# A change to a kernel

A Trainium2 kernel in raw Bass. Each change is traced through the code before it is run; then its result is given, and at the end why.

## The inputs

From the reference program:

~~~python
D_MODEL = 1024
BATCH = 1
SEQ = 512
DEPTH = 1
ATTN_HEADS = 8
ATTN_HEAD_DIM = 64
ATTN_V_DIM = 2 * ATTN_HEAD_DIM
ATTN_QBLOCK = 128
LAMBDA_BASE = 0.8
LAMBDA_SCALE = 0.6
LAMBDA_DECAY = 0.3
NUM_BUCKETS = 32
MAX_DISTANCE = 128
SSM_EXPAND = 2
D_INNER = SSM_EXPAND * D_MODEL
SSM_HEAD_DIM = 64
SSM_HEADS = D_INNER // SSM_HEAD_DIM
SSM_GROUPS = 8
SSM_HEADS_PER_GROUP = SSM_HEADS // SSM_GROUPS
D_STATE = 128
CONV_WIDTH = 4
SSM_CHUNK = 128
CONV_DIM = D_INNER + 2 * SSM_GROUPS * D_STATE
N_BRANCHES = 2
N_EXPERTS = 32
TOP_K = 4
D_EXPERT = D_MODEL
SWIGLU_LIMIT = 7.0
SWIGLU_ALPHA = 1.702
MOE_BLOCK = 128
RMS_EPS = 1e-6
SSM_EPS = 1e-5
Q_COLS = ATTN_HEADS * 2 * ATTN_HEAD_DIM
K_COLS = ATTN_HEADS * 2 * ATTN_HEAD_DIM
V_COLS = ATTN_HEADS * ATTN_V_DIM
Z_COLS = D_INNER
XBC_COLS = CONV_DIM
DT_COLS = SSM_HEADS
GATE_COLS = N_BRANCHES * D_MODEL
IN_COLS = Q_COLS + K_COLS + V_COLS + Z_COLS + XBC_COLS + DT_COLS + GATE_COLS
~~~

The reference program's inputs, by name, type and shape:

~~~text
x: float32 [1, 512, 1024]
g_mix: float32 [1, 1024]
w_in: float32 [1, 1024, 11296]
q_norm_g: float32 [1, 64]
k_norm_g: float32 [1, 64]
lambda_q1: float32 [1, 64]
lambda_k1: float32 [1, 64]
lambda_q2: float32 [1, 64]
lambda_k2: float32 [1, 64]
attn_sub_g: float32 [1, 128]
rel_bias: float32 [32, 8]
w_attn_o: float32 [1, 1024, 1024]
conv_w: float32 [1, 4, 4096]
conv_b: float32 [1, 4096]
dt_bias: float32 [1, 32]
a_log: float32 [1, 32]
d_skip: float32 [1, 32]
ssm_norm_g: float32 [1, 2048]
w_ssm_o: float32 [1, 2048, 1024]
w_out: float32 [1, 1024, 1024]
g_ffn: float32 [1, 1024]
w_router: float32 [1, 1024, 32]
b_router: float32 [1, 32]
w1: float32 [1, 32, 1024, 2048]
b1: float32 [1, 32, 2048]
w2: float32 [1, 32, 1024, 1024]
b2: float32 [1, 32, 1024]
~~~

## The kernel

This version passes the check below. Parts that the changes do not touch are left out, as marked.

~~~python
import math
from contextlib import ExitStack
import numpy as np
import concourse.bass as bass
from concourse import mybir
F32 = mybir.dt.float32
F32R = mybir.dt.float32r
I32 = mybir.dt.int32
U32 = mybir.dt.uint32
ALU = mybir.AluOpType
ACT = mybir.ActivationFunctionType
AX = mybir.AxisListType.X
P = 128
D = 1024
T = 512
KT = D // P
NT = T // P
# ... lines 18 to 25 left out
MRAW, MSPLIT = 3, 3
TILE_PIECES = 5
GRAW, GSPLIT = 2, 2
# ... lines 29 to 43 left out
E = 32
TOPK = 4
CAP, CS = 128, 64
# ... lines 47 to 50 left out
NB = E + NOV + 1
# ... lines 52 to 55 left out
PLACE = {"S": [("S", n) if m == 1 else ("B", n) for m, n in STEP],
         "B": [("B", 4 + n) if m == 1 else ("S", KT + n) for m, n in STEP]}
RAW, RAW_OV, SPLIT = 8, 6, 3
# ... lines 59 to 72 left out
W = 2 * D
# ... lines 74 to 100 left out
    def __init__(self, sem, per_step=1, unit=1, base=0):
        self.sem, self.per_step, self.unit = sem, per_step, unit
        self.first = base + (1 if unit == 1 else 0)
    def at(self, step, k):
        assert k > 0 or self.first or not isinstance(step, int) or step > 0
        return step * (self.per_step * self.unit) + (k * self.unit + self.first)
# ... lines 107 to 109 left out
class Again:
    def __init__(self, sem, base):
        self.sem, self.base = sem, base
    def at(self, n):
        return self.base + n
class Chain:
    def __init__(self, sem, per_step=0):
        self.sem, self.per_step, self.base, self.n = sem, per_step, 0, 0
# ... lines 118 to 120 left out
    def link(self, ins):
        self.n += 1
        ins.then_inc(self.sem, 1)
        at = self.base + self.n
        self.eng.wait_ge(self.sem, at if self.step is None else self.step * self.per_step + at)
    def end(self, steps=1):
        if self.step is not None:
            assert self.n == self.per_step, ("links per step", self.n, self.per_step)
        self.base += self.n * steps
        self.n = 0
class Arena:
    def __init__(self, tensor, size):
        self.t, self.size, self.at = tensor, size, 0
    def reset(self, at=0):
        self.at = at
# ... lines 136 to 152 left out
def decoder_layer(nc, x, small, consts, onehot_rows, gffn, rel_bias, par, w_mix, w_dt, w_tail, w_rt, w1, w2, b12,
                  tok_ids, pads, out):
    with ExitStack() as ctx:
        def sb(name, shape, dt=F32):
            return ctx.enter_context(nc.sbuf_tensor(name, shape, dt))
# ... lines 158 to 161 left out
        h2_rows = nc.dram_tensor("h2_rows", (T, D), F32, kind="Internal").ap()
# ... lines 163 to 170 left out
        bank = [ctx.enter_context(nc.psum_tensor(f"bank{b}", [P, 512], F32)) for b in range(8)]
# ... lines 172 to 176 left out
        keep = sb("keep", [P, 23552])
# ... lines 178 to 185 left out
        def cn(name, a=0, n=None):
            o, w = CONST[name]
            return cst[:, o + a:o + (w if n is None else a + n)]
        ident, tri, after, ones, block_ones = cn("ident"), cn("tri"), cn("after"), cn("ones"), cn("block")
# ... lines 190 to 254 left out
        dt_ready, dt_read, a_ready, cums_ready, decays_ready = (
            sem("dt_ready"), sem("dt_read"), sem("a_ready"), sem("cums_ready"), sem("decays_ready"))
        acum_ready, acum_out = Again(dt_read, 2), rows_in[0]
        dist_ready, dist_read, dist_out, lam_ready = sem("dist_ready"), sem("dist_read"), sem("dist_out"), sem("lam_ready")
# ... lines 259 to 281 left out
        dve_step, act_step = Chain(sem("dve_step")), Chain(sem("act_step"))
# ... lines 283 to 289 left out
        gffn_in, wrt_in, b12_in = Again(ident_in, 16), Again(wdt_in, 16), Again(small_in, 16)
        res_ready, wout_used, x1_ready = sem("res_ready"), sem("wout_used"), sem("x1_ready")
        x1T_ready, x1T_read, rstd_ready = Again(hT_banks, 2 * NT), Again(hT_read, 2 * NT), Again(rms_ready, NT)
        gw_ready, x1g_ready, h2_ready = Again(hlo_ready, NT), Again(hhi_ready, 2 * NT), Again(h_ready, NT)
        h2_out = [sem(f"h2_out{t}") for t in range(2)]
        logit_ready, mask_ready, pos_ready = sem("logit_ready"), sem("mask_ready"), sem("pos_ready")
        hot_ready, hot_used, table_ready, slots_ready = (sem("hot_ready"), sem("hot_used"), Again(dtp_ready, 1),
                                                         Again(dtp_read, 1))
        iota_ready, route_consts = Chain(sem("iota_ready")), sem("route_consts")
        total_ready, count_ready, order_ready, rank_ready, blocks_ready = (
# ... lines 300 to 306 left out
        hi_ready, lo_ready, b_used, s_used = sem("hi_ready"), sem("lo_ready"), sem("b_used"), sem("s_used")
        gather_b, gather_s = sig("gather_b", 1, 16), sig("gather_s", 1, 16)
        tx_ready, xh_ready, xl_ready = sig("tx_ready", 2), sig("xh_ready", 2), sig("xl_ready", 2)
        ta_ready, ah_ready, al_ready = sig("ta_ready", 2), sig("ah_ready", 2), sig("al_ready", 2)
        sl_ready, u_ready, act_ready, yrow_ready = (sig("sl_ready", 2), sig("u_ready", 2), sig("act_ready", 2),
                                                    sig("yrow_ready", 2))
        txs_ready, xsm_ready, tas_ready, as_ready = sig("txs_ready"), sig("xsm_ready"), sig("tas_ready"), sig("as_ready")
# ... lines 314 to 319 stand in the diff
        fin_in = [Again(x_in[t], 32) for t in range(NT)]
        cols_ready, hot_last = sem("cols_ready"), sem("hot_last")
# ... lines 322 to 325 left out
        mixT = keep[:, 0:12288].rearrange("p (a n) -> p a n", a=3 * KT)
# ... lines 327 to 330 left out
        wout_in = (Again(piece_in[0].sem, (HEADS * PIECES // MRAW + 2) * 16),
                   Again(piece_in[1].sem, (HEADS * PIECES // MRAW + 1) * 16),
                   Again(piece_in[2].sem, (HEADS * PIECES // MRAW + 1) * 16))
# ... lines 334 to 343 left out
        first = [big[:, 6 * W + n * W:7 * W + n * W] for n in range(SPLIT)]
        x1_buf = keep[:, 0:4096].rearrange("p (a n) -> p a n", a=NT)
        h2_buf = keep[:, 5632:7680].rearrange("p (a n) -> p a n", a=2)
# ... lines 347 to 349 left out
        gffn_sb, wrt_sb, onehot = lasting.take(D), lasting.take(KT, E), lasting.take(NT * TOPK, E)
        mv, mif, place, wgt, wsum, cnt, rank = (lasting.take(NT, 8), lasting.take(NT, TOPK), lasting.take(NT * TOPK),
# ... lines 352 to 354 left out
        NID = CAP + NT * TOPK + 1
        slot_no, entry1, row1 = yn[:, 0:CAP], yn[:, CAP:NID - 1], yn[:, NID - 1:NID]
        key_row0, key_col0, e_col = yn[:, NID:NID + E], yn[0:E, NID + E:NID + E + 1], yn[0:E, NID + E + 1:NID + E + 2]
        rt = Arena(keep, 9856)
        rt.reset(8704)
        slot_hot, lg = rt.take(2, TOPK * CAP), rt.take(NT, E)
        rt = Arena(keep, 11776)
        rt.reset(10240)
        id_hot, picked = rt.take(2, TOPK * E), rt.take(TOPK, E)
        iota_i, mask, before, total = rt.take(NID).bitcast(I32), rt.take(NT, E), rt.take(NT, E), rt.take(E)
        key_row, key_col, less, more_, place_hot = (rt.take(E), rt.take(1)[0:E], rt.take(E)[0:E], rt.take(E)[0:E],
# ... lines 366 to 379 left out
        mi = sb("mi", [P, NT, 8], U32)
        share = sb("share", [P, NT * TOPK])
        slots, rows = sb("slots", [CAP, NB], I32), sb("rows", [CAP, NB], I32)
        row_half, y_half_row, small_row = (sb(name, [P, E], I32) for name in ("row_half", "y_half_row", "small_row"))
        blk_exp = sb("blk_exp", [P, NB + 1], I32)
        ex = Arena(keep, 12288)
        ex.reset(5632)
# ... lines 387 to 392 stand in the diff
        w_lo = parts("w_lo", [P, SPLIT, W], big_base, 6 * W)
        x_hi, x_lo = parts("x_hi", [P, KT, P], keep_base, 12288), parts("x_lo", [P, KT, P], keep_base, 12288 + D)
        a_hi, a_lo = parts("a_hi", [P, KT, P], keep_base, 12288 + 2 * D), parts("a_lo", [P, KT, P], keep_base, 12288 + 3 * D)
        bias_hl = parts("bias_hl", [P, D + 512], keep_base, 4096)
        pick_b, pick_s = parts("pick_b", [P, P], keep_base, 17920), parts("pick_s", [P, P], keep_base, 17920 + P)
        small_mem = Arena(keep, 20480)
# ... lines 399 to 413 left out
        bias_ready = sem("bias_ready")
        x_rows = x.rearrange("a s d -> (a s) d")
        with nc.Block() as block:
# ... lines 417 to 495 left out
            def _(pool):
                prime(pool, seg_ready, xs_ready, gidx_ready, sidx_ready, pickb_ready, picks_ready, *spare_used[0:2])
                pool.wait_ge(decays_ready, 3)
                with pool.Fori(0, HEADS) as i:
# ... lines 500 to 502 left out
                    def make_seg(u):
                        pool.wait_ge(rows_in[u % 2].sem, rows_in[u % 2].at(i, u // 2 + 1))
                        of = seg_of[u % 2].rearrange("p k (h c) -> p k h c", h=2)
# ... lines 506 to 755 left out
            def _(dve):
# ... lines 757 to 777 left out
                def low(t):
                    r = (slice(None), slice(None), slice(t * P, (t + 1) * P))
                    dve.wait_ge(hhi_ready, 2 * (t + 1))
                    dve.tensor_tensor(h_lo[r], hT[r], h_hi[r].bitcast(F32), ALU.subtract).then_inc(hlo_ready, 1)
# ... lines 782 to 989 left out
            def _(pe):
# ... lines 991 to 1038 left out
                def project(j, n, k0=0, k1=KT):
# ... lines 1040 to 1042 left out
                    hi, lo = wm_hi[n % MSPLIT], wm_lo[n % MSPLIT]
# ... lines 1044 to 1067 left out
                def body(i, more):
                    def project_vz(t):
                        free_proj(i, 6 + t)
                        pe.wait_ge(plo_ready.sem, plo_ready.at(i, PIECES))
                        hi, lo = (w[:].rearrange("p (a b) -> p a b", a=KT) for w in (vz_hi, vz_lo))
# ... lines 1073 to 1229 left out
            def _(sp):
# ... lines 1231 to 1248 left out
                for t in range(NT):
                    if t:
                        sp.wait_ge(glo_ready.sem, glo_ready.at(0, N + 7 - t))
                    sp.dma_start(x1_buf[:, t], x_rows[t * P:(t + 1) * P, :]).then_inc(x_in[t], 16)
# ... lines 1253 to 1257 left out
                sp.dma_start(gffn_sb, gffn).then_inc(gffn_in.sem, 16)
                for n in range(SPLIT):
                    sp.dma_start(first[n], w1[0, n]).then_inc(first_in[n].sem, 16)
                sp.wait_ge(y_filled, 16 * HEADS)
                sp.wait_ge(glo_ready.sem, glo_ready.at(0, N + KT))
                for n in range(2):
                    r = slice(2 * E * n, 2 * E * n + E)
                    sp.dma_start(b12_raw[r, :].rearrange("e (a n) -> e a n", a=3), b12.rearrange(
                        "e (a h n) -> e a h n", a=3, h=2)[:, :, n, :]).then_inc(b12_in.sem, 16)
                sp.wait_ge(bias_ready, 2)
                sp.dma_start(raw[6], w1[0, 6]).then_inc(raw_in[6], 16)
                for n in (3, 4, 5):
                    sp.wait_ge(wout_used, n - 2)
# ... lines 1271 to 1276 stand in the diff
                def load(s, m, n, e):
                    if m == 1:
# ... lines 1279 to 1285 left out
                def freed(j, kind, p):
                    q = place_of(j, kind, p) - RAW
                    if q < 0 and isinstance(j, int) and j == 0:
                        if KT + q >= SPLIT:
                            sp.wait_ge(lo_ready, KT + q + 1)
# ... lines 1291 to 1300 left out
                    of, i = PLACE[before[0]][before[1]]
                    if before[0] == "B" and isinstance(n, int) and n == NPAIR:
                        of, i = "S", KT + before[1]
                    if of == "B":
                        sp.wait_ge(lo_ready, b_unit(n, i) + 1)
# ... lines 1306 to 1366 left out
            def _(pe):
                def piece(i, m, to, x, start, stop):
                    pe.wait_ge(glo_ready.sem, glo_ready.at(i, piece_count(i, m)))
                    hi, lo = g_hi[m % GSPLIT], g_lo[m % GSPLIT]
# ... lines 1371 to 1397 left out
                def residual(t, between):
# ... lines 1399 to 1415 left out
                    for k in range(KT):
# ... lines 1417 to 1424 left out
                        if k == KT - 1:
# ... lines 1426 to 1433 stand in the diff
                        for k in range(4):
                            c = (4 * half + k) * P
                            ins = pe.transpose(bank[4 + half][:, k * P:(k + 1) * P], x1_buf[:, t, c:c + P], ident)
                        ins.then_inc(x1T_ready.sem, 1)
# ... lines 1438 to 1445 left out
                def positions(t):
                    pe.wait_ge(mask_ready, t + 1)
                    to = bank[6][:, (NT + t) * E:(NT + t + 1) * E]
                    if t:
                        pe.matmul(to, ones, mask[:, 0] if t == 1 else before[:, t], start=True, stop=False)
                    pe.matmul(to, tri, mask[:, t], start=(t == 0), stop=True).then_inc(pos_ready, 1)
# ... lines 1452 to 1460 stand in the diff
                        turn(t)
                    elif k == 3:
# ... lines 1463 to 1484 stand in the diff
                        if not isinstance(b, int) or b > 0:
                            pe.wait_ge(al_ready.sem, al_ready.at(b - 1, half + 1))
                        for k in range(4):
                            c = (4 * half + k) * P
                            ins = pe.transpose(bank[6 + half][:, k * CAP:(k + 1) * CAP], xg[:, c:c + P],
                                               ident[0:CAP, 0:CAP])
                        ins.then_inc(tx_ready.sem, 1)
# ... lines 1492 to 1495 left out
                def turn_act_b(b, small):
                    for half in range(2):
# ... lines 1498 to 1500 left out
                        for k in range(4):
                            ins = pe.transpose(bank[6 + half][:, k * CAP:(k + 1) * CAP],
                                               act_rows[:, down_rows(4 * half + k)], ident[0:CAP, 0:CAP])
                        ins.then_inc(ta_ready.sem, 1)
                def turn_act_s(b, more):
                    pe.wait_ge(acts_ready.sem, acts_ready.at(b, 1))
                    if more:
                        pe.wait_ge(xl_ready.sem, xl_ready.at(b + 1, 2))
# ... lines 1509 to 1522 stand in the diff
                    for c in range(2):
                        pe.matmul(bank[2 * c][:], pick_s[:], bias_hl[:, c * 512:(c + 1) * 512], start=True, stop=False)
                def bias2_b(b):
                    pe.wait_ge(al_ready.sem, al_ready.at(b, 2))
                    for c in range(2):
                        r = slice(2 * E * c, 2 * E * (c + 1))
                        ins = pe.matmul(bank[4 + c][:], pick_b[r], bias_hl[r, D:D + 512], start=True, stop=False)
# ... lines 1530 to 1534 left out
                def gate_up_b(u, s, n, first=False):
                    pe.wait_ge(lo_ready, u + 1)
                    if first and n % 4 == 0:
                        pe.wait_ge(xh_ready.sem, xh_ready.at(0, n // 4 + 1))
                    hi, lo = x_hi[:, n], x_lo[:, n]
                    for x_part, w_part in ((hi, w_hi), (hi, w_lo), (lo, w_hi)):
                        if first and n % 4 == 0 and x_part is lo:
                            pe.wait_ge(xl_ready.sem, xl_ready.at(0, n // 4 + 1))
# ... lines 1543 to 1546 left out
                def down_b(u, s, n):
                    pe.wait_ge(lo_ready, u + 1)
                    for k in (2 * n, 2 * n + 1):
                        hi, lo = a_hi[:, k], a_lo[:, k]
# ... lines 1551 to 1570 left out
                def unit(j, kind, p):
                    m, n = STEP[p]
                    of, i = PLACE[kind][p]
# ... lines 1574 to 1606 left out
                        unit(j, "B", p)
                    turn_act_b(j + 1, True)
# ... lines 1609 to 1617 stand in the diff
                turn_x_s(0)
                turn_act_b(0, True)
# ... lines 1620 to 1670 left out
                def head_ov():
                    pe.wait_ge(part_ready, NADD)
                    for t in range(NT):
                        pe.wait_ge(ovhot_ready, t + 1)
                        for k in range(TOPK):
                            ins = pe.matmul(bank[7][0:CAP, 0:NOV + 1], ov_hot[:, k], ovid_hot[:, k],
# ... lines 1677 to 1684 stand in the diff
                    act.wait_ge(proj_done.sem, proj_done.at(HEADS, len(GATES)))
                    act.wait_ge(graw_in[m % GRAW].sem, graw_in[m % GRAW].at(i, landed_raw(i, m)))
                    act.activation(g_hi[m % GSPLIT][:].rearrange("p a b -> p (a b)"), graw[:, m % GRAW],
                                   ACT.Copy).then_inc(ghi_ready.sem, 1)
                def split_out(k, used):
                    of, landed_, n = wout_raw(k)
                    act.wait_ge(gpiece_used.sem, gpiece_used.at(0, used))
                    act.wait_ge(landed_.sem, n)
                    act.activation(wout_hi[k][:], of, ACT.Copy).then_inc(ghi_ready.sem, 1)
                def ahead(i, m):
# ... lines 1695 to 1700 left out
                    act.activation(g_hi[n % GSPLIT][:].rearrange("p a b -> p (a b)"), graw[:, n % GRAW],
                                   ACT.Copy).then_inc(ghi_ready.sem, 1)
                def split_mix(a, b):
                    for n in MIX_ORDER[a:b]:
                        act.activation(mix_hi[:, 2 * n:2 * n + 2], mixT[:, 2 * n:2 * n + 2], ACT.Copy).then_inc(
# ... lines 1706 to 1712 left out
                def body(i):
                    for j in range(2):
                        m = j * TILE_PIECES
                        for g in range(2):
                            act.wait_ge(attn_out_read.sem if g == 0 else ssm_out_read.sem,
                                        (attn_out_read if g == 0 else ssm_out_read).at(i, j))
                            if isinstance(i, int) and i == 0:
                                of = (spare_b, y_b)[g] if j == 0 else bank[g]
# ... lines 1721 to 1734 left out
                        act.activation(merged_hi[r].rearrange("p a b -> p (a b)"),
                                       mergedT[r].rearrange("p a b -> p (a b)"), ACT.Copy).then_inc(mhi_ready.sem, 1)
# ... lines 1737 to 1746 left out
                for t in range(NT):
# ... lines 1748 to 1753 left out
                    act.wait_ge(x1g_ready.sem, x1g_ready.at(t + 1))
                    h2 = h2_buf[:, t % 2]
                    act.activation(h2, h2, ACT.Copy, scale=ms).then_inc(h2_ready.sem, 1)
                    act.wait_ge(h2_ready.sem, h2_ready.at(t + 1))
                    act.dma_start(h2_rows[t * P:(t + 1) * P, :], h2).then_inc(h2_out[t % 2], 16)
                    if t == 1:
                        act.wait_ge(bias_scaled, 4)
                        for r in (0, 2 * E):
                            act.activation(bias_hl[r:r + E, :], b12_raw[r:r + E, :], ACT.Copy).then_inc(bias_hi_ready, 1)
                ch.end()
                def split_at(u, s, r, count):
                    act.wait_ge(raw_in[r], count * 16)
                    if not isinstance(u, int) or u >= SPLIT:
                        act.wait_ge(b_used, u - SPLIT + 1)
                    act.activation(w_hi[:, s], raw[r], ACT.Copy).then_inc(hi_ready, 1)
                def split(j, kind, p):
                    of, i = PLACE[kind][p]
                    assert of == "B"
                    split_at(b_unit(j, i), (KT + i) % SPLIT, slot_of(j, kind, p), landed(j, kind, p))
# ... lines 1773 to 1780 stand in the diff
                def silu_b(b):
                    act.wait_ge(b_used, b * 12 + KT)
# ... lines 1783 to 1789 left out
                def take_act_b(b):
                    for half in range(2):
                        act.wait_ge(ta_ready.sem, ta_ready.at(b, half + 1))
                        act.activation(a_hi[:, 4 * half:4 * half + 4, 0:CAP], turned(half), ACT.Copy).then_inc(
                            ah_ready.sem, 1)
                def take_act_s(b):
                    act.wait_ge(tas_ready.sem, tas_ready.at(b, 1))
                    act.activation(a_s.rearrange("p a b -> p (a b)"), bank[7][:], ACT.Copy).then_inc(as_ready.sem, 1)
                def take_y_b(b, stored):
# ... lines 1799 to 1801 left out
                    for c in range(2):
                        act.activation(y_rows[:, c * 512:(c + 1) * 512], bank[4 + c][0:CAP], ACT.Copy).then_inc(
                            yrow_ready.sem, 1)
                def take_y_s(b):
# ... lines 1806 to 1808 left out
                    act.activation(y_s, bank[4][:], ACT.Copy).then_inc(yrows_ready.sem, 1)
# ... lines 1810 to 1830 left out
                    step_s(j, True)
                    step_b(j)
# ... lines 1833 to 1841 stand in the diff
                take_x_s(0)
                pairs(act, body, True, False)
# ... lines 1844 to 1862 left out
            def _(dve):
                def split(i, m):
                    dve.wait_ge(ghi_ready.sem, ghi_ready.at(i, piece_count(i, m)))
                    if isinstance(i, int) and i * GSTEP + m >= KT * TILE_PIECES:
                        k = i * GSTEP + m - KT * TILE_PIECES
                        hi, lo = wout_hi[k][:], wout_lo[k][:]
                    else:
                        hi, lo = (w[m % GSPLIT][:].rearrange("p a b -> p (a b)") for w in (g_hi, g_lo))
                    of = wout_raw(m)[0] if isinstance(i, int) and i == KT // 2 else graw[:, m % GRAW]
                    dve.tensor_tensor(lo, of, hi.bitcast(F32), ALU.subtract).then_inc(glo_ready.sem, 1)
# ... lines 1873 to 1883 left out
                def body(i):
                    for j in range(2):
# ... lines 1886 to 1908 left out
                        dve.tensor_tensor(merged_lo[r].rearrange("p a b -> p (a b)"), merged,
                                          merged_hi[r].rearrange("p a b -> p (a b)").bitcast(F32),
                                          ALU.subtract).then_inc(mlo_ready.sem, 1)
# ... lines 1912 to 1920 left out
                iota_e = cn("iota_e")
                mif16 = mif.rearrange("p t k -> p (t k)")
                def residual(t):
                    dve.wait_ge(x_in[t], 32)
                    for half in range(2):
                        dve.wait_ge(res_ready, t + 1 + (half if t == NT - 1 else 0))
# ... lines 1927 to 1934 stand in the diff
                        dve.tensor_copy(x1T[:, 4 * half:4 * half + 4],
                                        bank[4 + half][:].rearrange("p (a b) -> p a b", a=4)).then_inc(x1T_read.sem, 1)
                def choose(t):
                    n = slice(TOPK * t, TOPK * (t + 1))
# ... lines 1939 to 1948 left out
                    dve.tensor_reduce(mask[:, t], onehot[:, n].rearrange("p k e -> p e k"), AX, ALU.add).then_inc(
# ... lines 1950 to 1953 left out
                    elif t:
                        dve.tensor_tensor(total, before[:, t], mask[:, t], ALU.add).then_inc(total_ready.sem, 1)
                def find_places(t):
                    n = slice(TOPK * t, TOPK * (t + 1))
                    if t >= 2:
                        dve.wait_ge(hot_used, t - 1)
# ... lines 1960 to 1965 stand in the diff
                    dve.tensor_tensor(slot_hot[:, t % 2].rearrange("p (k s) -> p k s", k=TOPK), bcast_mid(slot_no, TOPK),
                                      bcast_inner(place[:, n], CAP), ALU.is_equal).then_inc(hot_ready, 1)
                def table_out(of, c, done):
                    ch.link(dve.tensor_scalar(blank[:, 0:of.shape[1]], of, 0.0, EMPTY, ALU.is_equal, ALU.mult))
                    ch.link(dve.scalar_tensor_tensor(out=slots[:, c], in0=of, scalar=-1.0, in1=blank[:, 0:of.shape[1]],
                                                     op0=ALU.add, op1=ALU.add))
                    dve.tensor_scalar(rows[:, c], slots[:, c], 2, None, ALU.logical_shift_right).then_inc(done, 1)
# ... lines 1973 to 1979 left out
                for r in (0, 2 * E):
                    b1_up, b2_raw = b12_raw[r:r + E, 512:D], b12_raw[r:r + E, D:D + 512]
                    dve.tensor_scalar(b1_up, b1_up, 1.0, None, ALU.add).then_inc(bias_scaled, 1)
# ... lines 1983 to 1989 stand in the diff
                        for n, r in enumerate((0, 2 * E)):
                            dve.wait_ge(bias_hi_ready, 1 + n)
# ... lines 1992 to 2006 stand in the diff
                                                 op1=ALU.add))
                dve.tensor_scalar(place_hot, iota_e[0:E], block_col, None, ALU.is_equal).then_inc(order_ready.sem, 1)
                dve.tensor_tensor(wgt, mv[:, :, 0:TOPK], mv[:, :, 0:1].to_broadcast([P, NT, TOPK]),
                                  ALU.subtract).then_inc(wgt_ready, 1)
# ... lines 2011 to 2022 stand in the diff
                def split(j, kind, p):
# ... lines 2024 to 2037 stand in the diff
                    dve.wait_ge(b_used, b * 12 + KT)
# ... lines 2039 to 2068 left out
                def add_spread(n):
# ... lines 2070 to 2072 left out
                    dve.tensor_tensor(x1_buf[:, t, c], bank[SPREAD[n]][:], x1_buf[:, t, c], ALU.add).then_inc(part_ready, 1)
# ... lines 2074 to 2104 left out
                def last_places():
                    ch.start(dve)
                    dve.wait_ge(wexp_ready, 1)
                    dve.wait_ge(blocks_ready.sem, blocks_ready.at(1))
# ... lines 2109 to 2130 left out
                    ch.link(dve.tensor_tensor(ce, cnt, shift, ALU.add))
                    ch.link(dve.tensor_scalar(ov, ce, float(CAP), None, ALU.is_gt))
                    for j in range(2, MAXQ + 1):
                        ch.link(dve.scalar_tensor_tensor(out=ov, in0=ce, scalar=float(j * CAP), in1=ov, op0=ALU.is_gt,
                                                         op1=ALU.add))
                    ch.link(dve.tensor_reduce(many_f, ov, AX, ALU.add))
# ... lines 2137 to 2148 stand in the diff
                for kind, n in ADD_ORDER:
                    if kind == "C":
# ... lines 2151 to 2224 left out
            def _(pool):
# ... lines 2226 to 2231 left out
                def gather(n, b, table, at, idx, dst, src, ready, done):
                    if isinstance(at, int):
                        idx = table[:, at:at + 1]
                        pool.sem_inc(ready.sem, 1)
                    else:
                        pool.tensor_copy(idx, table[:, bass.ds(at, 1)]).then_inc(ready.sem, 1)
                        pool.wait_ge(ready.sem, ready.at(b, 1))
                    carry_waits(n, b)
                    pool.indirect_dma_start(dst, None, src, bass.IndirectOffsetOnAxis(ap=idx, axis=0),
                                            bounds_check=src.shape[0] - 1, oob_is_err=False).then_inc(done.sem, 16)
# ... lines 2242 to 2256 left out
                def gather_big(b, at):
                    if not isinstance(b, int) or b > 0:
                        pool.wait_ge(tx_ready.sem, tx_ready.at(b - 1, 2))
                    gather(0, b, rows, at, g_idx[:, 0:1], xg, h2_rows, gidx_ready, gather_b)
# ... lines 2261 to 2264 left out
                def pick_big(b, e):
                    if not isinstance(b, int) or b > 0:
                        pool.wait_ge(b_used, b * 12 - 3)
                    pool.tensor_copy(pick_b[:, 0:CAP], pick_rows[:, bass.ds(e, 1)].to_broadcast(
                        [P, CAP])).then_inc(pickb_ready.sem, 1)
# ... lines 2270 to 2293 left out
                pool.tensor_scalar(key_row0, cn("iota_e"), -1.0, None, ALU.mult)
                pool.tensor_scalar(e_col, row1[0:E], -1.0, None, ALU.add)
                ch.link(pool.tensor_scalar(key_col0, row1[0:E], -1.0, 1.0, ALU.mult, ALU.add))
                pool.memset(key_col0[0:1], float(4 * T * E))
                pool.memset(spare[:], 0.0)
# ... lines 2299 to 2315 stand in the diff
                gather_small(0, e_small)
                pick_small(0, e_small)
                gather_big(1, expert(2))
                pairs(pool, body, True, True)
                e_big, e_small, e_done = expert(2 * NPAIR), expert(2 * NPAIR + 1), expert(2 * NPAIR - 1)
                pool.wait_ge(tx_ready.sem, tx_ready.at(NPAIR, 2))
# ... lines 2322 to 2425 left out
~~~

## The check

Each version is built for the chip and then run in the instruction-level simulator with its race detector on. The run must end, and the outputs must be finite and agree with the reference within bounds. A version can fail by a data race, a semaphore race, a deadlock, NaN or inf, wrong values, a read of memory that it has not written, or a refusal by the build. The simulator fills memory that was never written with NaN and refuses most reads of bytes that still belong to an earlier tile.

## Change 1, to the kernel above

~~~diff
--- before.py
+++ after.py
@@ -314,6 +314,7 @@
         sls_ready, us_ready, acts_ready, yrows_ready = (sig("sls_ready"), sig("us_ready"), sig("acts_ready"),
                                                         sig("yrows_ready"))
         yout_b, yout_s = sig("yout_b", 1, 16), sig("yout_s", 1, 16)
+        rows_first, hotf_ready = Again(lam_ready, 2), Again(decays_ready, 3)
         gidx_ready, sidx_ready, pickb_ready, picks_ready = (sig("gidx_ready"), sig("sidx_ready"), sig("pickb_ready"),
                                                             sig("picks_ready"))
         bias_scaled, bias_hi_ready, rows_out = sem("bias_scaled"), sem("bias_hi_ready"), sem("rows_out")
@@ -387,6 +388,7 @@
         xg, act_rows, y_rows = (ex.take(D)[0:CAP] for _ in range(3))
         u_buf, s_buf = act_rows.rearrange("p (c n) -> p c n", c=2), ex.take(2, 512)[0:CAP]
         xg_s = ex.take(D)[:, 0:512]
+        xg_first, hot_first, place_first = keep[0:CAP, 20480:20480 + D], slot_hot[:, 0, 0:CAP], sb("place_first", [P, 1])
         act_s, y_s, s_s = (ex.take(512) for _ in range(3))
         fin = big[:, 0:NT * TOPK * D].rearrange("p (n d) -> p n d", n=NT * TOPK)
         w_hi = parts("w_hi", [P, SPLIT, W], big_base, 9 * W)
@@ -1271,6 +1273,7 @@
                     sp.dma_start(raw[n], w1[0, n]).then_inc(raw_in[n], 16)
                 sp.wait_ge(wout_used, 6)
                 sp.wait_ge(res_ready, NT + 1)
+                sp.wait_ge(tx_ready.sem, tx_ready.at(0, 2))
                 sp.dma_start(raw[7], w1[0, 7]).then_inc(raw_in[7], 16)
                 def expert(b):
                     return sp.value_load(blk_exp[0:1, bass.ds(b, 1)], min_val=0, max_val=E - 1)
@@ -1426,8 +1429,8 @@
                             ins.then_inc(res_ready, 1)
                         if between:
                             between(t - 1, k)
-                def turn(t):
-                    for half in range(2):
+                def turn(t, halves=(0, 1)):
+                    for half in halves:
                         pe.wait_ge(x1_ready, 2 * t + half + 1)
                         if t:
                             pe.wait_ge(x1T_read.sem, x1T_read.at(2 * (t - 1) + half + 1))
@@ -1452,9 +1455,10 @@
                 def fill_table(t):
                     pe.wait_ge(hot_ready, t + 1)
                     for k in range(TOPK):
-                        ins = pe.matmul(bank[7][0:CAP, 0:E], slot_hot[:, t % 2, k * CAP:(k + 1) * CAP],
-                                        id_hot[:, t % 2, k * E:(k + 1) * E], start=(t == 0 and k == 0),
-                                        stop=(t == NT - 1 and k == TOPK - 1))
+                        ins = pe.matmul(bank[7][0:CAP, E:2 * E] if t == NT - 1 else bank[7][0:CAP, 0:E],
+                                        slot_hot[:, t % 2, k * CAP:(k + 1) * CAP],
+                                        id_hot[:, t % 2, k * E:(k + 1) * E], start=(t in (0, NT - 1) and k == 0),
+                                        stop=(t >= NT - 2 and k == TOPK - 1))
                     ins.then_inc(hot_used if t < NT - 1 else table_ready.sem, 1)
                 def route(t, k):
                     if k == 1:
@@ -1463,22 +1467,51 @@
                         logits(t)
                     elif k == 5:
                         positions(t)
-                    elif k == 7:
+                    elif k == 7 and t < NT - 2:
                         fill_table(t)
+                def bias1_b(b, of=(0, 1, 2, 3)):
+                    if not isinstance(b, int) or b > 0:
+                        pe.wait_ge(xl_ready.sem, xl_ready.at(b, 2))
+                    pe.wait_ge(pickb_ready.sem, pickb_ready.at(b, 1))
+                    for c in of:
+                        r = slice(2 * E * (c % 2), 2 * E * (c % 2 + 1))
+                        pe.matmul(bank[c][:], pick_b[r], bias_hl[r, (c // 2) * 512:(c // 2 + 1) * 512], start=True,
+                                  stop=False)
+                def first_rows():
+                    pe.wait_ge(h2_ready.sem, h2_ready.at(NT))
+                    pe.wait_ge(hotf_ready.sem, hotf_ready.at(1))
+                    for half in range(2):
+                        for k in range(4):
+                            c = (4 * half + k) * P
+                            pe.matmul(bank[4 + half][:, k * CAP:(k + 1) * CAP], h2_buf[:, (NT - 1) % 2, c:c + P],
+                                      hot_first, start=k == 0, stop=False)
+                    pe.wait_ge(gather_b.sem, gather_b.at(0, 1))
+                    for half in range(2):
+                        for k in range(4):
+                            c = (4 * half + k) * P
+                            ins = pe.matmul(bank[4 + half][:, k * CAP:(k + 1) * CAP], xg_first[:, c:c + P],
+                                            ident[0:CAP, 0:CAP], start=False, stop=k == 3)
+                        ins.then_inc(tx_ready.sem, 1)
                 residual(0, None)
                 for t in range(1, NT):
                     residual(t, route)
-                turn(NT - 1)
+                turn(NT - 1, (0,))
+                fill_table(NT - 2)
+                turn(NT - 1, (1,))
                 logits(NT - 1)
+                pe.wait_ge(bias_ready, 2)
+                bias1_b(0, (2, 3))
                 positions(NT - 1)
                 pe.wait_ge(total_ready.sem, total_ready.at(1))
-                pe.matmul(bank[4][:, 0:E], ones, total, start=True, stop=True)
-                pe.matmul(bank[4][0:E, 64:65], total, cn("ones", 0, 1), start=True, stop=True).then_inc(count_ready.sem, 1)
+                pe.matmul(bank[0][:, 0:E], ones, total, start=True, stop=True)
+                pe.matmul(bank[0][0:E, 64:65], total, cn("ones", 0, 1), start=True, stop=True).then_inc(count_ready.sem, 1)
+                first_rows()
                 fill_table(NT - 1)
                 pe.wait_ge(order_ready.sem, order_ready.at(1))
-                pe.matmul(bank[4][:, 128:128 + E], cn("ones")[0:E], less, start=True, stop=True)
-                pe.matmul(bank[4][:, 192:192 + E], e_col.to_broadcast([E, P]), place_hot, start=True,
+                pe.matmul(bank[7][:, 128:128 + E], cn("ones")[0:E], less, start=True, stop=True)
+                pe.matmul(bank[7][:, 192:192 + E], e_col.to_broadcast([E, P]), place_hot, start=True,
                           stop=True).then_inc(rank_ready.sem, 1)
+                bias1_b(0, (0, 1))
                 def turn_x_b(b):
                     pe.wait_ge(gather_b.sem, gather_b.at(b, 1))
                     for half in range(2):
@@ -1509,14 +1542,6 @@
                     for k in range(4):
                         ins = pe.transpose(bank[7][:, k * P:(k + 1) * P], act_s[:, down_rows(k)], ident)
                     ins.then_inc(tas_ready.sem, 1)
-                def bias1_b(b):
-                    if not isinstance(b, int) or b > 0:
-                        pe.wait_ge(xl_ready.sem, xl_ready.at(b, 2))
-                    pe.wait_ge(pickb_ready.sem, pickb_ready.at(b, 1))
-                    for c in range(4):
-                        r = slice(2 * E * (c % 2), 2 * E * (c % 2 + 1))
-                        pe.matmul(bank[c][:], pick_b[r], bias_hl[r, (c // 2) * 512:(c // 2 + 1) * 512], start=True,
-                                  stop=False)
                 def bias1_s(b):
                     pe.wait_ge(xsm_ready.sem, xsm_ready.at(b, 1))
                     pe.wait_ge(picks_ready.sem, picks_ready.at(b, 1))
@@ -1609,9 +1634,6 @@
                 def body(j):
                     step_s(j, True)
                     step_b(j)
-                pe.wait_ge(bias_ready, 2)
-                bias1_b(0)
-                turn_x_b(0)
                 for n in range(KT):
                     gate_up_b(n, n % SPLIT, n, True)
                 pe.wait_ge(gather_s.sem, gather_s.at(0, 1))
@@ -1677,8 +1699,10 @@
                                             start=(t == 0 and k == 0), stop=(t == NT - 1 and k == TOPK - 1))
                         ins.then_inc(ovhot_used if t < NT - 1 else ovtable_ready, 1)
                 overflow(pe, head_ov, body_ov)
-            def turned(half):
-                return bank[6 + half][:, 0:4 * CAP].rearrange("p (a b) -> p a b", a=4)
+            def turned(half, first=False):
+                return bank[(4 if first else 6) + half][:, 0:4 * CAP].rearrange("p (a b) -> p a b", a=4)
+            def is_first(b):
+                return isinstance(b, int) and b == 0
             @block.scalar
             def _(act):
                 def split(i, m):
@@ -1773,8 +1797,8 @@
                 def take_x_b(b):
                     for half in range(2):
                         act.wait_ge(tx_ready.sem, tx_ready.at(b, half + 1))
-                        act.activation(x_hi[:, 4 * half:4 * half + 4, 0:CAP], turned(half), ACT.Copy).then_inc(
-                            xh_ready.sem, 1)
+                        act.activation(x_hi[:, 4 * half:4 * half + 4, 0:CAP], turned(half, is_first(b)),
+                                       ACT.Copy).then_inc(xh_ready.sem, 1)
                 def take_x_s(b):
                     act.wait_ge(txs_ready.sem, txs_ready.at(b, 1))
                     act.activation(x_s.rearrange("p a b -> p (a b)"), bank[6][:], ACT.Copy).then_inc(xsm_ready.sem, 1)
@@ -1833,9 +1857,9 @@
                 for n in range(SPLIT):
                     act.wait_ge(first_in[n].sem, first_in[n].at(16))
                     act.activation(w_hi[:, n], first[n], ACT.Copy).then_inc(hi_ready, 1)
+                take_x_b(0)
                 act.wait_ge(wgt_ready, 1)
                 act.activation(wgt, wgt, ACT.Exp).then_inc(wexp_ready, 1)
-                take_x_b(0)
                 for n in range(SPLIT, KT):
                     split_at(n, n % SPLIT, n, 1)
                 silu_b(0)
@@ -1927,8 +1951,8 @@
                         c = slice(half * 512, (half + 1) * 512)
                         dve.tensor_tensor(x1_buf[:, t, c], bank[2 * (t % 2) + half][:], x1_buf[:, t, c],
                                           ALU.add).then_inc(x1_ready, 1)
-                def take_x1T(t):
-                    for half in range(2):
+                def take_x1T(t, halves=(0, 1)):
+                    for half in halves:
                         dve.wait_ge(x1T_ready.sem, x1T_ready.at(2 * t + half + 1))
                         if t:
                             dve.wait_ge(logit_ready, t)
@@ -1960,6 +1984,11 @@
                     dve.tensor_tensor(id_hot[:, t % 2].rearrange("p (k e) -> p k e", k=TOPK), onehot[:, n],
                                       bcast_inner(entry1[:, n], E), ALU.mult)
                     dve.wait_ge(pos_ready, t + 1)
+                    if t == NT - 1:
+                        ch.link(dve.tensor_tensor(place_first[:], bank[6][:, (NT + t) * E:(NT + t) * E + 1],
+                                                  mask[:, t, 0:1], ALU.mult))
+                        dve.tensor_scalar(hot_first, slot_no, place_first[:], None, ALU.is_equal).then_inc(
+                            hotf_ready.sem, 1)
                     ch.link(dve.tensor_tensor(picked, bcast_mid(bank[6][:, (NT + t) * E:(NT + t + 1) * E], TOPK),
                                               onehot[:, n], ALU.mult))
                     ch.link(dve.tensor_reduce(place[:, n], picked, AX, ALU.add))
@@ -1983,7 +2012,17 @@
                     dve.tensor_scalar(b2_raw, b2_raw, SWIGLU_ALPHA, None, ALU.mult).then_inc(bias_scaled, 1)
                 for t in range(1, NT):
                     residual(t)
-                    take_x1T(t)
+                    if t < NT - 1:
+                        take_x1T(t)
+                    else:
+                        take_x1T(t, (0,))
+                        dve.wait_ge(hot_used, NT - 1)
+                        table_out(bank[7][0:CAP, 0:1], slice(0, 1), rows_first.sem)
+                        take_x1T(t, (1,))
+                        dve.wait_ge(gffn_in.sem, gffn_in.at(16))
+                        dve.wait_ge(h2_out[t % 2], 16)
+                        dve.wait_ge(h2_ready.sem, h2_ready.at(t))
+                        dve.tensor_tensor(h2_buf[:, t % 2], x1_buf[:, t], gffn_sb, ALU.mult).then_inc(x1g_ready.sem, 1)
                     choose(t)
                     find_places(t)
                     if t == 1:
@@ -1992,15 +2031,13 @@
                             dve.tensor_tensor(bias_hl[r + E:r + 2 * E, :], b12_raw[r:r + E, :],
                                           bias_hl[r:r + E, :].bitcast(F32), ALU.subtract).then_inc(bias_ready, 1)
                 dve.wait_ge(count_ready.sem, count_ready.at(1))
-                ch.link(dve.scalar_tensor_tensor(out=key_row, in0=bank[4][:, 0:E], scalar=float(E), in1=key_row0,
+                ch.link(dve.scalar_tensor_tensor(out=key_row, in0=bank[0][:, 0:E], scalar=float(E), in1=key_row0,
                                                  op0=ALU.mult, op1=ALU.add))
-                ch.link(dve.scalar_tensor_tensor(out=key_col, in0=bank[4][0:E, 64:65], scalar=float(E), in1=key_col0,
+                ch.link(dve.scalar_tensor_tensor(out=key_col, in0=bank[0][0:E, 64:65], scalar=float(E), in1=key_col0,
                                                  op0=ALU.mult, op1=ALU.add))
                 ch.link(dve.tensor_scalar(more_, key_row[0:E], key_col, None, ALU.is_gt))
                 ch.link(dve.tensor_reduce(rank_col, more_, AX, ALU.add))
-                dve.wait_ge(table_ready.sem, table_ready.at(1))
-                table_out(bank[7][0:CAP, 0:E], slice(0, E), slots_ready.sem)
-                dve.tensor_copy(cnt, bank[4][:, 0:E])
+                dve.tensor_copy(cnt, bank[0][:, 0:E])
                 ch.link(dve.tensor_scalar(less, key_row[0:E], key_col, None, ALU.is_lt))
                 ch.link(dve.tensor_scalar(block_col, rank_col, float(NBIG), float(1 - 2 * NBIG), ALU.is_ge, ALU.mult))
                 ch.link(dve.scalar_tensor_tensor(out=block_col, in0=rank_col, scalar=2.0, in1=block_col, op0=ALU.mult,
@@ -2011,12 +2048,6 @@
                 def first_low(n):
                     dve.wait_ge(hi_ready, n + 1)
                     dve.tensor_tensor(w_lo[:, n], first[n], w_hi[:, n].bitcast(F32), ALU.subtract).then_inc(lo_ready, 1)
-                first_low(0)
-                dve.wait_ge(rank_ready.sem, rank_ready.at(1))
-                dve.tensor_copy(blk_exp[:, 0:E], bank[4][:, 192:192 + E]).then_inc(blocks_ready.sem, 1)
-                dve.tensor_copy(rank, bank[4][:, 128:128 + E])
-                first_low(1)
-                ch.end()
                 def split_at(u, s, r):
                     dve.wait_ge(hi_ready, u + 1)
                     dve.tensor_tensor(w_lo[:, s], raw[r], w_hi[:, s].bitcast(F32), ALU.subtract).then_inc(lo_ready, 1)
@@ -2024,14 +2055,14 @@
                     of, i = PLACE[kind][p]
                     assert of == "B"
                     split_at(b_unit(j, i), (KT + i) % SPLIT, slot_of(j, kind, p))
-                def low(b, hi, lo, ready, done):
+                def low(b, hi, lo, ready, done, first=False):
                     for half in range(2):
                         k = slice(4 * half, 4 * half + 4)
                         dve.wait_ge(ready.sem, ready.at(b, half + 1))
-                        dve.tensor_tensor(lo[:, k, 0:CAP], turned(half), hi[:, k, 0:CAP].bitcast(F32),
+                        dve.tensor_tensor(lo[:, k, 0:CAP], turned(half, first), hi[:, k, 0:CAP].bitcast(F32),
                                           ALU.subtract).then_inc(done.sem, 1)
                 def take_x_b(b):
-                    low(b, x_hi, x_lo, xh_ready, xl_ready)
+                    low(b, x_hi, x_lo, xh_ready, xl_ready, is_first(b))
                 def take_act_b(b):
                     low(b, a_hi, a_lo, ah_ready, al_ready)
                 def swiglu_b(b):
@@ -2137,12 +2168,24 @@
                     dve.tensor_copy(blk_exp[:, NB:NB + 1], many_f).then_inc(many_ready, 1)
                     ch.end()
                 take_x_b(0)
+                dve.wait_ge(rank_ready.sem, rank_ready.at(1))
+                dve.tensor_copy(rank, bank[7][:, 128:128 + E])
+                dve.tensor_copy(blk_exp[:, 0:E], bank[7][:, 192:192 + E]).then_inc(blocks_ready.sem, 1)
+                dve.wait_ge(table_ready.sem, table_ready.at(1))
+                ch.link(dve.tensor_copy(picked[0:CAP, 0], bank[7][0:CAP, 0:E]))
+                ch.link(dve.tensor_tensor(picked[0:CAP, 0], bank[7][0:CAP, E:2 * E], picked[0:CAP, 0], ALU.add))
+                table_out(picked[0:CAP, 0], slice(0, E), slots_ready.sem)
+                ch.end()
+                dve.wait_ge(slots_ready.sem, slots_ready.at(1))
                 for n, (to, of) in enumerate(SMALL_ROWS):
                     ins = dve.tensor_scalar(row_half[to], rows[of, 0:E], 2.0, float(n // 2), ALU.mult, ALU.add)
                 ins.then_inc(halves_ready, 1)
+                dve.wait_ge(lo_ready, 1)
+                first_low(1)
                 first_low(2)
                 for n in range(SPLIT, KT):
                     split_at(n, n % SPLIT, n)
+                dve.wait_ge(h2_out[1], 32)
                 swiglu_b(0)
                 pairs(dve, body, True, False)
                 step_s(NPAIR, False)
@@ -2299,17 +2342,23 @@
                 ch.link(pool.memset(key_row0[:, 0:1], float(4 * T * E)))
                 pool.tensor_copy(iota_i[:, 0:1], row1).then_inc(route_consts, 1)
                 pool.wait_ge(gffn_in.sem, gffn_in.at(16))
-                for t in range(NT):
+                for t in range(NT - 1):
                     pool.wait_ge(x1_ready, 2 * (t + 1))
                     if t >= 2:
                         pool.wait_ge(h2_out[t % 2], 16)
                     pool.tensor_tensor(h2_buf[:, t % 2], x1_buf[:, t], gffn_sb, ALU.mult).then_inc(x1g_ready.sem, 1)
+                pool.wait_ge(bias_ready, 2)
+                ch.link(pool.memset(xg_first, 0.0))
                 pool.wait_ge(res_ready, NT + 1)
                 pick_big(0, 0)
-                for t in range(2):
-                    pool.wait_ge(h2_out[t], 32)
+                pool.wait_ge(h2_out[0], 32)
+                pool.wait_ge(h2_out[1], 16)
+                pool.wait_ge(rows_first.sem, rows_first.at(1))
+                gather(0, 0, rows, 0, None, xg_first, h2_rows[0:(NT - 1) * P, :], gidx_ready, gather_b)
+                pool.wait_ge(hi_ready, 1)
+                pool.tensor_tensor(w_lo[:, 0], first[0], w_hi[:, 0].bitcast(F32), ALU.subtract).then_inc(lo_ready, 1)
+                pool.wait_ge(h2_out[1], 32)
                 pool.wait_ge(slots_ready.sem, slots_ready.at(1))
-                gather_big(0, 0)
                 pool.wait_ge(blocks_ready.sem, blocks_ready.at(1))
                 e_small = expert(1)
                 pool.wait_ge(halves_ready, 1)
~~~

### Trace

1. Hunks in order.
- New counters `rows_first` on `lam_ready` (base 2) and `hotf_ready` on `decays_ready` (base 3).
- New `xg_first` = `keep[0:128, 20480:21504]`, `hot_first` = `slot_hot[:, 0, 0:128]`, `place_first` [128, 1].
- SP: waits `tx_ready.at(0, 2)` before loading `raw[7]`.
- PE: `turn` by halves. `fill_table` sends t=3 to `bank[7][:, 32:64]`. `fill_table(2)` leaves `route`. `bias1_b` is split by bank. New `first_rows` accumulates in banks 4 and 5. Counts move to bank 0, rank and blocks to bank 7. `turn_x_b(0)` is removed.
- `turned` takes `first`. ACT: `take_x_b(0)` reads banks 4/5 and precedes the Exp.
- DVE: `take_x1T` by halves, `place_first` and `hot_first` at t=3, an early `table_out` of column 0, the t=3 `h2_buf` product moved from Pool, counts read from bank 0, rank, blocks and the full table moved after `take_x_b(0)`, new waits on `lo_ready` and `h2_out[1]`.
- Pool: loop to t=2, memset and gather of `xg_first`, writes `w_lo[:, 0]`, `gather_big(0, 0)` removed.

2. Can the new order deadlock? `fill_table(2)` needs `hot_ready` 3, from `find_places(2)`, which needs `pos_ready` 3 from `route(2, 5)` inside `residual(3)`. DVE then runs `residual(3)`, `take_x1T(3, (0,))` and waits `hot_used` 3. PE issues `turn(3, (0,))`, then `fill_table(2)`, which raises it to 3. In `first_rows`, `h2_ready.at(4)` needs the DVE product issued before `choose(3)`. `hotf_ready` follows `positions(3)`. `gather_b.at(0, 1)` needs `rows_first`, raised before `take_x1T(3, (1,))`. `carry_waits` is left out. The printed waits form no cycle.

3. Is `hot_first` overwritten while in use? Slot 0 of `slot_hot` is last read by `fill_table(2)`, and `find_places(3)` begins with `dve.wait_ge(hot_used, t - 1)` = 2, which alone is too weak. The earlier `dve.wait_ge(hot_used, NT - 1)` = 3 covers it. At t=3 the regular one-hot goes to slot 1, a different range.

4. Bank 7, early read. DVE reads `bank[7][:, 0:1]` after `hot_used` 3. The next PE write, `fill_table(3)`, waits `hot_ready` 4, raised by a later DVE instruction behind the chain links of `table_out`. Its `start` clears written-bits only, so columns 0:32 keep the sum of tiles 0 to 2. The late reads wait `rank_ready` and `table_ready`. The add takes one PSUM input and one SBUF input, which is legal.

5. Bank 6 at t=3: the new product reads column 224 after `pos_ready` 4, beside `mask[:, 3, 0:1]` in SBUF. `place_first` is linked before its use as a pointer scalar. Tokens outside expert 0 get 0. Whether `slot_no` avoids 0 is set in lines left out.

6. Accumulation in `first_rows`. For bank 4, k=0 has `start=True` and clears the bits of the whole bank on all four quadrants. The Trainium skill, PSUM — Partial Sum Buffer, states that a matmul without the first flag overwrites where the bit is clear and adds where it is set. So k=1..3 overwrite columns 128:512, and the second round adds `xg_first.T`. Bank 5 behaves alike. The last readers, `take_x1T(3)` halves 0 and 1, raise `x1T_read`, and `logits(3)` consumes their output; its wait line is left out. Rows of `xg_first` with an out-of-range index keep the linked memset zero. The values close.

7. Bank 0 counts against `bias1_b(0, (0, 1))`. PE writes `bank[0][:, 0:32]` and column 64, then raises `count_ready`. DVE reads them into `key_row` and `key_col` with links. Next comes `dve.tensor_copy(cnt, bank[0][:, 0:E])`, with no increment. After it stands `ch.link(dve.tensor_scalar(less, ...))`, further links, and `place_hot` raising `order_ready`. PE waits `order_ready.at(1)`, then `bias1_b(0, (0, 1))` overwrites bank 0. The order rests on a later DVE increment covering an earlier DVE read. The same skill page states that the VectorE queue is strict FIFO, which supports this. The suspicion is reduced, though the copy carries no signal of its own.

8. `bias1_b(0, (2, 3))` writes banks 2 and 3, last read by DVE `residual(3)` (banks 2·1+half). `turn(3)` waits `x1_ready` 7 and 8 first, which orders it. `pick_big(0, 0)` precedes through `pickb_ready.at(0, 1)`.

9. Bank 7 after the table. The removed `turn_x_b(0)` followed `gather_b`, which followed `slots_ready`. Now the next PE writes after `gate_up_b` wait `lo_ready` ≥ 2, raised by `first_low(1)`, which DVE issues after `dve.wait_ge(slots_ready.sem, slots_ready.at(1))`. All bank 7 reads precede it. `gate_up_b(0)` writes banks 0 to 3 only as far as printed.

10. `lo_ready` has two producers now. Pool raises it to 1 after `hi_ready` 1. DVE waits `lo_ready` 1 before raising 2 and 3, so the count stays unambiguous. Does the `w_lo[:, 0]` write collide? `w_lo` lies at offset 6W of `big`, and `first[n]` at 6W + nW, the same offset, so the write is in place over the DMA'd `first[0]`. ACT read it after `first_in[0]`, and Pool waits `hi_ready` 1, which orders both.

11. `h2_buf[:, 1]` at t=3. DVE waits `h2_out[1]` 16 (store of tile 1) and `h2_ready.at(3)`. It reads `x1_buf[:, 3]`, written by DVE `residual(3)` raising `x1_ready` 8. PE `turn(3, (1,))` waited on 8, and DVE waited `x1T_ready.at(8)` afterwards, so the read follows by a chain. `x1g_ready` gets Pool increments 1..3, then DVE's. ACT raised `h2_ready` 3 only after `x1g_ready.at(3)`, so the fourth increment comes after.

12. Aliases of `h2_buf`. `ex` starts at 5632: `xg` = 5632:6656 is `h2_buf[:, 0]`, and `act_rows` = 6656:7680 is `h2_buf[:, 1]`. `swiglu_b(0)` writes `act_rows` after the new `h2_out[1]` 32 wait, and after `take_x_b(0)`, which follows `first_rows`. `gather_big(1)` writes `xg` after `h2_out[0]` 32 and `tx_ready.at(0, 2)`. `s_buf` = 8704:9728 overlaps `slot_hot`; `silu_b(0)` waits `b_used` 8, after `fill_table(3)` in matmul order.

13. Table `rows[:, 0]`. The first gather reads it as its index. The late `table_out` rewrites `rows[:, 0:32]`. DVE reaches it after `take_x_b(0)`, behind `xh_ready`, `tx_ready` and PE's wait on `gather_b.at(0, 1)`, so the gather has completed. The gather source, tiles 0 to 2, is covered by `h2_out[0]` 32 and `h2_out[1]` 16. That 16 is the store of tile 1 alone only if tile 3's store is not filling the count. ACT issues tile 3's store after `x1g_ready.at(4)`, which DVE raised after seeing 16. The count is safe.

14. `xg_first` at 20480:21504 lies beyond `small_mem` (limit 20480). The new SP wait suggests `raw[7]` overlaps it, and that wait orders the load after PE's reads. Earlier users of these bytes are in lines left out; the memset follows only `bias_ready` 2 and `x1_ready` 6.

15. `wgt` Exp moves later; `last_places` still waits `wexp_ready`. `hotf_ready.at(1)` = 4 agrees with `pool.wait_ge(decays_ready, 3)`. The base 2 of `lam_ready` is not printed.

16. Weighing. No fault follows from the printed lines. The remaining risks are the unsignalled `cnt` copy from bank 0, the earlier owner of `xg_first`, and the two counter bases. The riskiest new access is `bias1_b(0, (0, 1))` overwriting bank 0, closed by `pe.wait_ge(order_ready.sem, order_ready.at(1))` behind the chain links that follow the copy. The version is expected to pass.

Verdict before the run: it passes the check (chance of passing: 66 in 100).

### Result

The version passed the check. It also gave the right result on a Trainium2 chip.

## Why change 1 passed

A near version failed with a data race:

~~~text
PsumBankConflict: PSUM bank conflict (core 0): DVE READ(bank6) and the earlier PE WRITE(bank6) both use PSUM bank 6, partitions 0-31, and nothing orders them: the earlier instruction is PE instruction #3778 and engine DVE is only synchronized with PE instructions through #3777.
Prior Instruction I-4750 :  PE Matmult wait:S[dist_ready]>=2 out=[dt.float32@bank6_set+256:[[512, 128], [1, 32]]] in=[dt.float32@keep_set+11025:[[23552, 128], [1, 32]], dt.float32@cst_set+384:[[721, 128], [1, 128]]] start_tensor_calc=True stop_tensor_calc=True tile_size=(128, 128) tile_position=(0, 0) 
[cut]
~~~

From that version to this one (the hunks that bear on the fault; 2 others are left out):

~~~diff
--- before.py
+++ after.py
@@ -1470,9 +1470,9 @@
                     elif k == 7 and t < NT - 2:
                         fill_table(t)
-                def bias1_b(b):
+                def bias1_b(b, of=(0, 1, 2, 3)):
                     if not isinstance(b, int) or b > 0:
                         pe.wait_ge(xl_ready.sem, xl_ready.at(b, 2))
                     pe.wait_ge(pickb_ready.sem, pickb_ready.at(b, 1))
-                    for c in range(4):
+                    for c in of:
                         r = slice(2 * E * (c % 2), 2 * E * (c % 2 + 1))
                         pe.matmul(bank[c][:], pick_b[r], bias_hl[r, (c // 2) * 512:(c // 2 + 1) * 512], start=True,
@@ -1501,15 +1501,16 @@
                 logits(NT - 1)
                 pe.wait_ge(bias_ready, 2)
-                bias1_b(0)
+                bias1_b(0, (2, 3))
                 positions(NT - 1)
                 pe.wait_ge(total_ready.sem, total_ready.at(1))
-                pe.matmul(bank[6][:, 256:256 + E], ones, total, start=True, stop=True)
-                pe.matmul(bank[6][0:E, 320:321], total, cn("ones", 0, 1), start=True, stop=True).then_inc(count_ready.sem, 1)
+                pe.matmul(bank[0][:, 0:E], ones, total, start=True, stop=True)
+                pe.matmul(bank[0][0:E, 64:65], total, cn("ones", 0, 1), start=True, stop=True).then_inc(count_ready.sem, 1)
                 first_rows()
                 fill_table(NT - 1)
                 pe.wait_ge(order_ready.sem, order_ready.at(1))
-                pe.matmul(bank[6][:, 384:384 + E], cn("ones")[0:E], less, start=True, stop=True)
-                pe.matmul(bank[6][:, 448:448 + E], e_col.to_broadcast([E, P]), place_hot, start=True,
+                pe.matmul(bank[7][:, 128:128 + E], cn("ones")[0:E], less, start=True, stop=True)
+                pe.matmul(bank[7][:, 192:192 + E], e_col.to_broadcast([E, P]), place_hot, start=True,
                           stop=True).then_inc(rank_ready.sem, 1)
+                bias1_b(0, (0, 1))
                 def turn_x_b(b):
                     pe.wait_ge(gather_b.sem, gather_b.at(b, 1))
@@ -2031,11 +2032,11 @@
                                           bias_hl[r:r + E, :].bitcast(F32), ALU.subtract).then_inc(bias_ready, 1)
                 dve.wait_ge(count_ready.sem, count_ready.at(1))
-                ch.link(dve.scalar_tensor_tensor(out=key_row, in0=bank[6][:, 256:256 + E], scalar=float(E), in1=key_row0,
+                ch.link(dve.scalar_tensor_tensor(out=key_row, in0=bank[0][:, 0:E], scalar=float(E), in1=key_row0,
                                                  op0=ALU.mult, op1=ALU.add))
-                ch.link(dve.scalar_tensor_tensor(out=key_col, in0=bank[6][0:E, 320:321], scalar=float(E), in1=key_col0,
+                ch.link(dve.scalar_tensor_tensor(out=key_col, in0=bank[0][0:E, 64:65], scalar=float(E), in1=key_col0,
                                                  op0=ALU.mult, op1=ALU.add))
                 ch.link(dve.tensor_scalar(more_, key_row[0:E], key_col, None, ALU.is_gt))
                 ch.link(dve.tensor_reduce(rank_col, more_, AX, ALU.add))
-                dve.tensor_copy(cnt, bank[6][:, 256:256 + E])
+                dve.tensor_copy(cnt, bank[0][:, 0:E])
                 ch.link(dve.tensor_scalar(less, key_row[0:E], key_col, None, ALU.is_lt))
                 ch.link(dve.tensor_scalar(block_col, rank_col, float(NBIG), float(1 - 2 * NBIG), ALU.is_ge, ALU.mult))
~~~

The tightest place was the PSUM bank for the count matmuls. The deciding rule is in the Trainium skill, PSUM — Partial Sum Buffer, and the message applies the same rule: two engines on one bank and quadrant collide unless a semaphore orders them, even at different columns.

The near version wrote `bank[6][:, 256:256 + E]`, the `bank6_set+256` matmul of the message, behind `total_ready.at(1)` only. DVE raises `total_ready` in `choose(3)`, before `find_places(3)` reads `bank[6]` columns 224:256 behind `pos_ready` 4. That wait covers `positions(3)`, not the matmul after it, which fits DVE being synchronized through #3777 while the write is #3778. The reader is cut from the message; it is likely one of those `find_places(3)` reads.

This version writes `bank[0][:, 0:E]`. The last earlier DVE read of bank 0 is `residual(2)`, ordered through `x1_ready`, and the new reads wait `count_ready.at(1)`. Bank 0 is free only because `bias1_b(0, (2, 3))` leaves it alone. `bias1_b(0, (0, 1))` overwrites it after `pe.wait_ge(order_ready.sem, order_ready.at(1))`, raised by the `place_hot` instruction behind all three bank 0 reads. Before the change the counts stood in `bank[4]`, which `first_rows` now takes. Rank and blocks in bank 7 are read after `rank_ready.at(1)`.

The trace in hindsight. The forecast was right. Step 7 covered the later overwrite of the count bank: `order_ready.at(1)` holds `bias1_b(0, (0, 1))` behind the bank 0 reads; step 8 covered banks 2 and 3. No step checked that the count write avoids the bank `find_places(3)` reads. Step 14 is false in "follows only `bias_ready` 2 and `x1_ready` 6": the memset also follows `gffn_in.at(16)` and, at t=2, `h2_out[0]` 16. Its limit of 20480 for `small_mem` matches the printed `Arena(keep, 20480)`. Steps 2, 5, 6, 9, 14 and 15 rested on left-out lines; the `raw[7]` overlap was a guess. The pass and the chip result clear the `cnt` copy, the earlier owner of `xg_first` and both counter bases for this run.

To carry over. When a matmul output moves to another PSUM bank, list every VectorE or ScalarE access to that whole bank, at any column, and find the semaphore that orders each one.
